# A change to a kernel

A Trainium2 kernel in raw Bass. Each change is traced through the code before it is run; then its result is given, and at the end why.

## The inputs

From the reference program:

~~~python
D_MODEL = 2048
BATCH = 1
SEQ = 512
DEPTH = 2
D_MIX = D_MODEL
BR = D_MIX // 4
CONV_A_WIDTH = 3
ATT_HEADS = 8
ATT_HEAD_DIM = BR // ATT_HEADS
DILATIONS = ((128, 1), (512, 4), (2048, 16))
BLK = 128
REL_BUCKETS = 32
REL_MAX_DIST = 2048
LRU_HEADS = 8
LRU_HEAD_DIM = BR // LRU_HEADS
CONV_C_WIDTH = 4
LRU_C = 8.0
S5_CH = 16
S5_GROUPS = BR // S5_CH
S5_STATE = 64
N_IN = 4 * BR + 4 * BR + 2 * BR + 2 * BR
ALPHA = (2 * DEPTH) ** 0.25
BETA = (8 * DEPTH) ** -0.25
LN_EPS = 1e-5
kernel_name = "hybrid_parallel_conv_dilattn_rglru_s5"
~~~

The reference program's inputs, by name, type and shape:

~~~text
x: float32 [1, 512, 2048]
c: float32 [1, 2048]
rel_bias: float32 [32, 8]
w_ada: float32 [2, 2048, 6144]
b_ada: float32 [2, 6144]
w_in: float32 [2, 2048, 6144]
conv_a: float32 [2, 3, 512]
conv_c: float32 [2, 4, 512]
conv_c_b: float32 [2, 512]
lru_wa: float32 [2, 8, 64, 64]
lru_ba: float32 [2, 512]
lru_wx: float32 [2, 8, 64, 64]
lru_bx: float32 [2, 512]
lru_lambda: float32 [2, 512]
s5_lam_re: float32 [2, 32, 64]
s5_lam_im: float32 [2, 32, 64]
s5_log_dt: float32 [2, 32]
s5_b_re: float32 [2, 32, 64, 16]
s5_b_im: float32 [2, 32, 64, 16]
s5_c_re: float32 [2, 32, 16, 64]
s5_c_im: float32 [2, 32, 16, 64]
s5_d: float32 [2, 512]
s5_w_glu: float32 [2, 512, 512]
s5_b_glu: float32 [2, 512]
w_out: float32 [2, 2048, 2048]
ln_g: float32 [2, 2048]
ln_b: float32 [2, 2048]
~~~

## The kernel

This version passes the check below. Parts that the changes do not touch are left out, as marked.

~~~python
import math
from contextlib import ExitStack
import numpy as np
import concourse.bass as bass
from concourse import mybir
F32 = mybir.dt.float32
F32R = mybir.dt.float32r
I32 = mybir.dt.int32
ALU = mybir.AluOpType
ACT = mybir.ActivationFunctionType
AX_X = mybir.AxisListType.X
P = 128
D = 2048
S = 512
DEPTH = 2
BR = D // 4
KT = D // P
CT = BR // P
ST = S // P
N_IN = 12 * BR
HEADS = 8
HD = BR // HEADS
CH = 16
NS = 64
SQ = 4
TC = P
ALPHA = (2 * DEPTH) ** 0.25
EPS = 1e-5
NEG = -1e30
ROUND = 12582912.0
TWO_PI = 6.2831845
LRU_C = 8.0
GELU_C = math.sqrt(2 / math.pi)
UNITS = ("d_u", "c_x", "q", "k", "v", "c_g", "d_g", "a_c", "a_x", "b_g", "a_g", "a_b")
COLUMN = dict(a_b=0, a_c=1, a_x=2, a_g=3, q=4, k=5, v=6, b_g=7, c_x=8, c_g=9, d_u=10, d_g=11)
HALF = 2 * len(UNITS)
KH = KT // 2
NRAW, NHL = 3, 2
W_OUT = 32
BY_TOKENS = 28
PAIRS_AT = [n for n in range(2, 26) for _ in range(2 if 9 <= n <= 12 or 21 <= n <= 24 else 1)]
OUT_K = (4, 5, 2, 3, 0, 1, 6, 7)
AHEAD_OF_GLU = 6
EARLY_K = [2 * kk + j for kk in OUT_K[:AHEAD_OF_GLU] for j in range(2)]
OP_PLACE = {2 * kk + j: 2 * i + j for i, kk in enumerate(OUT_K) for j in range(2)}
ADA_RING = 4
PRO_RING = 4
PRO_TILES = 2 * KT
EARLY = 4
EARLY_BANK = (5, 6, 0, 1)
EARLY_N = 2 * EARLY
DVE_LO = EARLY_N
KQ = KT // 4
EXTRA_RAW = [sum(n % NRAW == i for n in range(EARLY, EARLY_N)) for i in range(NRAW)]
# ... lines 55 to 65 stand in the diff
ROWS = {}
_n = 0
for _name, _rows in (("conv_a", 12), ("conv_c", 16), ("conv_c_b", 4), ("lru_ba", 4), ("lru_bx", 4),
                     ("lru_lambda", 4), ("s5_d", 4), ("s5_b_glu", 4), ("ln_g", 16), ("ln_b", 16),
                     ("s5_lam_re", 16), ("s5_lam_im", 16)):
    ROWS[_name] = (_n, _rows)
    _n += _rows
N_ROWS = _n
def bucket_of(d):
    if d < 16:
        return d
    return min(31, 16 + int(np.float32(math.log(d / 16) / math.log(128)) * np.float32(16)))
def half_unit(n, first=False):
    if first and n < EARLY:
        return n, 0
    return n // 2, n % 2
def pair_of(n):
    return PAIRS[n % 2], 2 + (n - EARLY) // 2
def unit_end(u, first=False):
    return EARLY + 2 + u // 2 if first and u < EARLY else 2 * u + 1
DRIVE = (((2, 0), (3, 0)), ((4, 1), (7, 0)), ((2, 1), (3, 1)), ((4, 2), (7, 2)))
class Signal:
    def __init__(self, sem, per=0, first=0):
        self.sem, self.per, self.first, self.local = sem, per, first, 0
    def at(self, n, step=0):
        return step * self.per + (self.first + n)
class Line:
    def __init__(self, eng):
        self.eng, self.step, self.last = eng, 0, None
    def __call__(self, ins, sig, n=1):
        ins.then_inc(sig.sem, n)
        sig.local += n
        self.last = sig
        return ins
    def settle(self):
        self.eng.wait_ge(self.last.sem, self.last.at(self.last.local, self.step))
    def enter(self, step, *sigs):
        self.step = step
        for s in sigs:
            s.local = 0
def trunk(nc, A, out):
# ... lines 107 to 109 left out
    with ExitStack() as ctx:
# ... lines 111 to 114 left out
        with ExitStack() as opening_only:
            opening_only.enter_context(nc.sbuf_tensor("op_hi_early", [P, KH, S], F32R))
            pro = opening_only.enter_context(nc.sbuf_tensor("pro", [P, PRO_RING, D], F32))
# ... lines 118 to 127 left out
        ada_in = sb("ada_in", [P, ADA_RING, S])
        ada_acc = sb("ada_acc", [P, 3, S])
        work = sb("work", [P, 20, S])
        with ExitStack() as loop_only:
            def early(name, shape):
                return loop_only.enter_context(nc.sbuf_tensor(name, shape, F32))
            late = early("late", [P, 4, S])
            bias_t = early("bias_t", [P, 2, S])
# ... lines 136 to 166 left out
        u_d, xc, q_t, k_t, v_t = (work[:, i, :] for i in range(5))
        u_swap = work[:, 17, :]
        s5_s = [work[:, 5 + i, :] for i in range(5)]
        s5_cc = s5_s[3][:, 0:256].rearrange("p (i g s) -> p i g s", i=2, g=2)
        s5_raw = s5_s[4][:, 0:256].rearrange("p (i s) -> p i s", i=4)
        w_glu = work[:, 5:9, :]
        v_s = work[:, 10, :].rearrange("p (k d) -> p k d", k=ST)
        prob = work[:, 11:14, :].rearrange("p a b -> p (a b)")
        lru_s = [work[:, 11 + i, :] for i in range(3)]
        p_t = [(work[:, 14, :], work[:, 15, :]), (q_t, k_t)]
        gx = work[:, 16:18, :]
        gt = work[:, 18:20, :]
        silu_d = late[:, :, :]
        ax = xp[:, 3:3 + S]
        gel = s5_s[3]
        glu_w_hi, glu_w_lo = y_round[:, 4:8, :], y_round[:, 0:4, :]
        glu_y_hi, glu_y_lo = y_round[:, 8:12, :], w_lo_x[:, :, :].rearrange("p i (a t) -> p (i a) t", t=S)
        gate_b = work[:, 0:4, :]
        scale_acc = [ada_acc[:, 0, :], ada_acc[:, 1, :], ada_acc[:, 2, :], work[:, 12, :]]
        glu_t = work[:, 14:18, :]
        ln_prev = work[:, 4:12, :].rearrange("p (i a) b -> p i (a b)", i=2)
        ln_last = [v.rearrange("p a b -> p (a b)") for v in (work[:, 14:18, :], ada_in[:, :, :])]
        scaled_pieces = [(t, D // 2 * i, D // 2 * (i + 1)) for t in range(2) for i in range(2)]
        whole_pieces = [(2, 0, D)] + [(3, S * i, S * (i + 1)) for i in range(4)]
        out_hi = [w_hi[:, 0, :], w_hi[:, 1, :], w_hi_x[:, 0, :], w_hi_x[:, 1, :]]
        out_lo = [w_lo[:, 0, :], w_lo[:, 1, :], w_lo_x[:, 0, :], w_lo_x[:, 1, :]]
        def before(n):
            return BY_TOKENS if n == W_OUT - 1 else n + 1 - NHL
        def slot_of(n):
            return {29: 2, 30: 3}.get(n, n % NHL)
        mix = work[:, 13, :]
        scale_sums = work[:, 18, :]
        x_turned = {KH + i: work[:, at, :] for i, at in enumerate((5, 6, 10, 11, 12, 13, 14, 15))}
        hf = work[:, 16:18, :]
        brow = ada_acc[0:HEADS, :, :].rearrange("p a b -> p (a b)")[:, 0:1280].rearrange("p (a b) -> p a b", a=2)
        rows = [late[:, 2 * l, P * l:P * l + 2 * P].rearrange("p (a b) -> p a b", a=2) for l in range(DEPTH)]
        mask_row = late[0:32, 1, P:2 * P]
        dt_row = late[0:16, 1, 2 * P:4 * P]
# ... lines 205 to 214 stand in the diff
        prob_of = [[prob[:, at:at + P * (t + 1)] for t, at in enumerate(P_AT)],
                   [ada_acc[:, 2, 0:P], prob[:, 1280:1536], ada_acc[:, 2, P:S], v_t]]
        TURNS = ((0,), (1, 3), (2,))
        TURN_AT = {0: 0, 1: 0, 3: 3 * P, 2: 0}
        bank = [ctx.enter_context(nc.psum_tensor(f"bank{i}", [P, S], F32)) for i in range(8)]
        const_done = signal("const_done")
        setup_dma = signal("setup_dma")
        row_dma = signal("row_dma")
        turned = signal("turned")
        setup_own = signal("setup_own")
        bias_own = signal("bias_own")
        param_own = signal("param_own")
        setup_dve = signal("setup_dve")
        setup_act = signal("setup_act")
        bias_row = signal("bias_row")
        bias_io = signal("bias_io")
        x_io = signal("x_io")
        out_dma = signal("out_dma")
        pro_in = [signal(f"pro_in{i}") for i in range(PRO_RING)]
        pro_used = signal("pro_used")
        sums_out = signal("sums_out")
        scaled = signal("scaled")
        sum_dma = signal("sum_dma")
        first_lo_done = signal("first_lo_done")
        sums_turned = signal("sums_turned")
        x_kept = signal("x_kept")
        class Layer:
            pass
        layers = []
        in_both = {}
        def both_layers(name, each):
            if name not in in_both:
                in_both[name] = signal(name)
            return Signal(in_both[name].sem, 0, each * len(layers))
        for l in range(DEPTH):
            s, n = Layer(), f"_{l}"
            s.raw_in = [signal(f"raw_in{i}" + n, HALF // NRAW * 16, 0 if l else 16 * EXTRA_RAW[i]) for i in range(NRAW)]
            s.hi_done = signal("hi_done" + n, HALF)
# ... lines 253 to 281 left out
            s.ada_in = [signal(f"ada_in{i}" + n, s.ada // ADA_RING * 16) for i in range(ADA_RING)]
# ... lines 283 to 313 left out
        def state_tiles(ct):
            y_0, y_1 = (y_t[:, bass.ds(ct + 4 * b, 1), :].rearrange("p o t -> p (o t)") for b in (0, 1))
            return [(y_0, y_1), (work[:, 15, :], s5_s[3]), (s5_s[4], k_t), (work[:, 16, :], work[:, 18, :])]
# ... lines 317 to 321 left out
        def _(sp):
            sp.dma_start(c_row, A["c"].rearrange("b (t p) -> (b t) p", p=P)).then_inc(setup_dma.sem, 16)
            sp.dma_start(rel[:, :], A["rel_bias"].rearrange("b h -> h b"),
                         allow_slow_non_contiguous=True).then_inc(setup_dma.sem, 16)
            def raw_load(l, step, n):
                s, (u, half) = layers[l], half_unit(n, l == 0 and step == 0)
                at = step * P + COLUMN[UNITS[u]] * BR
                sp.wait_ge(s.raw_used.sem, s.raw_used.at(n + 1 - NRAW, step))
                if l == 0 and step == 0 and EARLY <= n < EARLY_N:
                    units, quarter = pair_of(n)
                    for i in range(2):
                        at = COLUMN[UNITS[units[i]]] * BR
                        sp.dma_start(raw[:, n % NRAW, S * i:S * (i + 1)].rearrange("p (k n) -> p k n", k=KQ),
                                     w_in_v[0, :, KQ * quarter:KQ * (quarter + 1), at:at + P]).then_inc(s.raw_in[n % NRAW].sem, 16)
                    return
                sp.dma_start(raw[:, n % NRAW, :].rearrange("p (k n) -> p k n", k=KH),
                             w_in_v[l, :, half * KH:(half + 1) * KH, at:at + P])\
                    .then_inc(s.raw_in[n % NRAW].sem, 16)
            def s5_loads(l, step):
                s = layers[l]
                if step:
                    sp.wait_ge(s.c_done.sem, s.c_done.at(SQ, step - 1))
                for i, name in enumerate(("s5_b_re", "s5_b_im")):
                    src = A[name][l].rearrange("(s g) p c -> (g p) s c", g=2)
                    sp.dma_start(s5_raw[:, i, :].rearrange("p (s c) -> p s c", s=SQ),
                                 src[:, step * SQ:(step + 1) * SQ, :]).then_inc(s.s5_in.sem, 16)
                for i, name in enumerate(("s5_c_re", "s5_c_im")):
                    src = A[name][l].rearrange("g c p -> (g c) p")
                    sp.dma_start(s5_raw[:, 2 + i, :], src[step * P:(step + 1) * P, :]).then_inc(s.s5_in.sem, 16)
            RAW_AT = {9: 0, 15: 1, 18: 2, 22: 3, 26: 4, 29: 5, 31: 6}
            def x_load(a, b):
                w = slice(P * a, P * b)
                sp.dma_start(z[:, :, w], x_v[:, :, w]).then_inc(x_io.sem, 16)
            for a in range(PRO_TILES):
                if a == 6:
                    x_load(0, KH)
                if a == 17:
                    s5_loads(0, 0)
                if a in (22, 28):
                    x_load(KH + KQ * (a // 28), KH + KQ * (a // 28 + 1))
                if a in RAW_AT:
                    raw_load(0, 0, RAW_AT[a])
# ... lines 364 to 377 stand in the diff
                def lru_loads(step):
                    if step:
                        sp.wait_ge(s.full[6].sem, s.full[6].at(1, step - 1))
                    for i, name in enumerate(("lru_wa", "lru_wx")):
                        src = A[name][l].rearrange("h i j -> (h i) j")
                        for h in range(2):
                            at = step * P + 64 * h
                            sp.dma_start(lru_w[64 * h:64 * h + 64, i, 64 * h:64 * h + 64], src[at:at + 64, :])\
                                .then_inc(s.mix_in.sem, 16)
                def bias_loads(step):
                    if step:
                        sp.wait_ge(s.to_act.sem, s.to_act.at(2, step - 1))
                    elif l:
                        sp.wait_ge(layers[l - 1].mm_done.sem, layers[l - 1].mm_done.at(W_OUT, CT))
                    for h in range(2):
                        row = bias_rows_d[step * 2 + h, 0, 0:1]
                        src = bass.AP(tensor=bias_rows_d.tensor, offset=row.offset + P - 1,
                                      ap=[[640 - 8, P // 8], [640 - 1, 8], [1, S]])
                        sp.dma_start(bias_t[:, h, :], src).then_inc(s.mix_in.sem, 16)
                def ada_load(a, step, src):
                    sp.wait_ge(s.ada_used.sem, s.ada_used.at(a + 1 - ADA_RING, step))
                    sp.dma_start(ada_in[:, a % ADA_RING, :], src).then_inc(s.ada_in[a % ADA_RING].sem, 16)
                per_place = len(ADA_CHUNKS[l])
                def ada_loads(step, place):
                    for a in range(place * per_place, (place + 1) * per_place):
                        of, part = ADA_CHUNKS[l][a // KT]
                        ada_load(a, step, w_ada_v[of, a % KT, :, step * S + part * P:(step + 1) * S + part * P])
                if l == 0:
                    raw_load(0, 0, EARLY_N - 1)
# ... lines 407 to 420 stand in the diff
                        if step or n >= NRAW:
                            raw_load(l, step, n)
                        if l and step == 0 and n == NRAW - 1:
                            s5_loads(l, 0)
                            lru_loads(0)
                        if l and step == 0 and n == NRAW:
                            for t in range(2, ST):
                                sp.wait_ge(layers[l - 1].xn.sem, t + 1 + t // (ST - 1))
                                sp.dma_start(xn_v[:, t, :], z[:, t, :]).then_inc(x_io.sem, 16)
                        if l and step == 0 and n == NRAW + 1:
                            bias_loads(0)
                        if step < CT - 1:
                            if n == 12:
                                lru_loads(step + 1)
                            if n == 18:
                                bias_loads(step + 1)
                            if n == 22:
                                s5_loads(l, step + 1)
                        for place, at_half in enumerate(FIRST_ADA_AT):
                            if l == 0 and step == 1 and at_half == HALF + n:
                                ada_loads(0, place)
                        for place, at_half in enumerate(FIRST_ADA_AT if first else ADA_AT):
                            if (at_half if first else max(at_half, 2 - step)) == n:
                                ada_loads(step, place)
                def scale_pair(pair):
                    for a in (2 * pair, 2 * pair + 1):
                        at = 16 * P + S * (a // KT)
                        ada_load(a, CT, w_ada_v[l + 1, a % KT, :, at:at + S])
                for n in range(W_OUT):
                    chunk, kk = n // 8, OUT_K[n % 8]
                    sp.wait_ge(s.raw_used.sem, s.raw_used.at(n + 1 - NRAW, CT))
                    sp.dma_start(raw[:, n % NRAW, :].rearrange("p (k n) -> p k n", k=2),
                                 w_out_v[l, :, 2 * kk:2 * kk + 2, chunk * S:(chunk + 1) * S])\
                        .then_inc(s.raw_in[n % NRAW].sem, 16)
                    for pair in range(CT * KT // 2 if l < DEPTH - 1 else 0):
                        if n == (pair if pair < 2 else PAIRS_AT[pair - 2] + NRAW):
                            scale_pair(pair)
                    if n == NRAW - 1:
                        sp.wait_ge(s.step_end.sem, s.step_end.at(0, CT))
# ... lines 460 to 484 left out
                if l < DEPTH - 1:
                    sp.wait_ge(s.raw_used.sem, s.raw_used.at(W_OUT, CT))
                    for n in range(NRAW):
                        raw_load(l + 1, 0, n)
# ... lines 489 to 491 left out
                else:
                    for i, (t, a, b) in enumerate(whole_pieces):
# ... lines 494 to 498 left out
        def _(pool):
# ... lines 500 to 540 left out
            for l, s in enumerate(layers):
# ... lines 542 to 558 left out
            for i, (t, a, b) in enumerate(scaled_pieces):
# ... lines 560 to 562 left out
        def _(act):
# ... lines 564 to 596 left out
            for l, s in enumerate(layers):
# ... lines 598 to 609 left out
                def split_hi_first(n):
                    loads = n // NRAW + 1 + sum(m % NRAW == n % NRAW for m in range(EARLY, n + 1))
# ... lines 612 to 635 left out
                if l == 0:
# ... lines 637 to 640 left out
                    for n in range(NHL, EARLY):
# ... lines 642 to 644 left out
                    split_hi_first(EARLY)
# ... lines 646 to 648 left out
                    split_hi_first(EARLY + 1)
                    for k in range(KH + KQ, KT):
                        keep(k)
                    split_hi_first(EARLY + 2)
# ... lines 653 to 655 left out
                def act_step(ct, first=False, negate_from=0):
                    def unit(name):
                        u = UNITS.index(name)
                        act.wait_ge(s.mm_done.sem, s.mm_done.at(unit_end(u, first) + 1, ct))
                        return bank[EARLY_BANK[u] if first and u < EARLY else u % 2][:, :], s.free[u % 2]
# ... lines 661 to 707 left out
                    def after(name):
                        u = UNITS.index(name)
                        return EARLY_N - 1 + u // 2 if first and u < EARLY else unit_end(u) + 2
# ... lines 711 to 715 left out
                    for n in range(EARLY_N - 1 if first else 2, HALF):
# ... lines 717 to 742 left out
                        if n == EARLY_N + 2 and first:
# ... lines 744 to 746 left out
                        if n == 13:
                            act.wait_ge(s.full[7].sem, s.full[7].at(2, ct))
                            act.wait_ge(s.pv_done.sem, s.pv_done.at(0, ct))
                            act.activation(work[:, 10, :], bank[7][:, :], ACT.Copy).then_inc(s.free[7].sem, 1)
# ... lines 751 to 812 left out
                for t in range(ST):
                    if l < DEPTH - 1 and t == ST - 1:
                        first_hi(layers[l + 1], 0)
                        first_neg(layers[l + 1], 0)
                        first_hi(layers[l + 1], 1)
                        act.wait_ge(s.scale_sum.sem, 1)
                        act.activation(scale_sums, bank[0][:, :], ACT.Copy).then_inc(s.scale_kept.sem, 1)
                    act.wait_ge(s.var.sem, t + 1)
                    act.activation(mv[:, t, 2:3], mv[:, t, 1:2], ACT.Sqrt, bias=consts[:, 1:2], scale=1.0)\
                        .then_inc(s.std.sem, 1)
                    if l < DEPTH - 1 and t == ST - 1:
                        first_neg(layers[l + 1], 1)
                    for i, (of, a, b) in enumerate(scaled_pieces if l == DEPTH - 1 else ()):
                        if of == t:
                            act.wait_ge(s.xn.sem, i + 1)
                            act.activation(z[:, t, a:b], z[:, t, a:b], ACT.Copy, scale=mv[:, t, 3:4]).then_inc(scaled.sem, 1)
        @block.tensor
        def _(pe):
            def turn(out_, in_, sig):
                n = in_.shape[0]
                return pe.transpose(out_, in_, ident[0:n, 0:n]).then_inc(sig.sem, 1)
            pe.sem_inc(layers[0].mm_done.sem, NHL)
            pe.sem_inc(layers[0].hi_used.sem, NHL)
            pe.wait_ge(const_done.sem, 12)
            pe.wait_ge(setup_dma.sem, 32)
            turn(bank[3][:, 0:KT], c_row, turned)
            def turn_parameters():
                pe.wait_ge(row_dma.sem, 16 * 14 * DEPTH)
                for l in range(DEPTH):
                    turn(bank[0][:, N_ROWS * l:N_ROWS * (l + 1)], rows[l][0:N_ROWS, 0, :], turned)
                    turn(bank[1][:, 48 * l:48 * (l + 1)], rows[l][0:48, 1, :], turned)
                turn(bank[5][:, 0:32], mask_row[:, :], turned)
                pe.wait_ge(setup_own.sem, 1)
                for l in range(DEPTH):
                    turn(bank[4][:, 16 * l:16 * (l + 1)], dt_row[:, P * l:P * (l + 1)], turned)
            pe.wait_ge(setup_dve.sem, 2)
            def pro_tile(a):
                begin, end = max(b for b in (0, *PRO_ENDS) if b <= a), min(b for b in PRO_ENDS if b > a)
                loads = a // PRO_RING + 1 + max(0, (a - KT) // PRO_RING + 1)
                pe.wait_ge(pro_in[a % PRO_RING].sem, 16 * loads)
# ... lines 853 to 859 stand in the diff
                    pe.wait_ge(setup_dve.sem, 3)
                else:
                    pe.wait_ge(layers[0].hs.sem, part)
                pe.wait_ge(sums_out.sem, part + 1)
                for j in range(4):
                    mm = pe.transpose(bank[4][:, P * j:P * (j + 1)], cond_sums[:, part % 2, P * j:P * (j + 1)], ident[:, :])
                mm.then_inc(sums_turned.sem, 1)
            for a in range(KT):
                if a == 8:
                    turn_parameters()
                pro_tile(a)
            for l, s in enumerate(layers):
                def lo_ready(n, step):
                    slot = s.lo_in[n % NHL]
                    pe.wait_ge(slot.sem, slot.at(16 * (n // NHL + 1), step))
                def channel(k):
                    if l:
                        to = bank[3 + k % 4]
                        if k >= 4:
                            pe.wait_ge(s.op_hi.sem, k - 3)
                            if k % 2:
                                pe.wait_ge(s.hf_odd.sem, (k - 5) // 2 + 1)
                            else:
                                pe.wait_ge(s.hf_done.sem, (k - 4) // 2 + 1)
                    else:
                        half, i = k // KH, k % KH
                        to = bank[EARLY_TURN[half][i % len(EARLY_TURN[half])]]
                        pe.wait_ge(x_io.sem, 16 * (k // KQ if half else 1))
                        last = k - 3 if half == 0 else KH - 1
                        if half and i >= 2:
                            pe.wait_ge(x_kept.sem, i - 1)
                        elif last >= 0:
                            pe.wait_ge(s.op_hi.sem, last + 1)
                            if last % 2 or half:
                                pe.wait_ge(s.hf_odd.sem, (last + 1) // 2)
                            if last % 2 == 0 or half:
                                pe.wait_ge(s.hf_done.sem, last // 2 + 1)
                        if half == 0 and i == 2:
                            pe.wait_ge(s.hs.sem, 1)
# ... lines 899 to 901 left out
                def early_pass(n, tiles=()):
                    o = bank[EARLY_BANK[n]][:, :]
                    if n == 0:
                        ahead = [k for k in range(2) if EARLY_TURN[0][k] != 2]
                        for k in ahead:
                            channel(k)
                        turn_sums(0)
                        for k in range(len(ahead), 2):
                            channel(k)
                    pe.wait_ge(s.hi_done.sem, s.hi_done.at(n + 1))
                    for k in range(KH):
                        w = slice(P * k, P * (k + 1))
                        if n == 0:
                            pe.wait_ge(s.op_hi.sem, k + 1)
                        pe.matmul(o, w_hi[:, n % NHL, w], op_hi[k], start=k == 0, stop=False)
                        if n == 0:
                            if k == 0:
                                pe.wait_ge(first_lo_done.sem, n + 1)
                            if k + 2 < KH:
                                channel(k + 2)
                            pe.wait_ge(s.op_lo.sem, k + 1)
                        mm = pe.matmul(o, w_hi[:, n % NHL, w], op_lo[k], start=False, stop=False)
                        if k == KH - 1:
                            mm.then_inc(s.hi_used.sem, 1)
                        if n == 0:
                            mm = pe.matmul(o, w_lo[:, n % NHL, w], op_hi[k], start=False, stop=False)
                            if k == 0:
                                mm.then_inc(s.raw_used.sem, 1)
                            if k == KH - 1:
                                mm.then_inc(s.mm_done.sem, 1)
                        beside(n, k, tiles)
                    if n == 0:
                        return
                    pe.wait_ge(first_lo_done.sem, n + 1)
                    for k in range(KH):
                        w = slice(P * k, P * (k + 1))
                        mm = pe.matmul(o, w_lo[:, n % NHL, w], op_hi[k], start=False, stop=False)
                        if k == 0:
                            mm.then_inc(s.raw_used.sem, 1)
                    mm.then_inc(s.mm_done.sem, 1)
                def beside(n, j, tiles):
                    if j in tiles:
# ... lines 944 to 951 stand in the diff
                            for i, u in enumerate(units) for j in range(KQ)]
                def early_pair(n, tiles=()):
                    pe.wait_ge(s.hi_done.sem, s.hi_done.at(n + 1))
                    pe.wait_ge(s.op_hi.sem, KQ * (pair_of(n)[1] + 1))
                    pe.wait_ge(s.op_lo.sem, KQ * (pair_of(n)[1] + 1))
                    for j, (o, w, k) in enumerate(pair_blocks(n)):
                        pe.matmul(o, w_hi[:, n % NHL, w], op_hi[k], start=False, stop=False)
                        mm = pe.matmul(o, w_hi[:, n % NHL, w], op_lo[k], start=False, stop=False)
                        if j == 2 * KQ - 1:
                            mm.then_inc(s.hi_used.sem, 1)
                        beside(n, j, tiles)
                    pe.wait_ge(first_lo_done.sem, n + 1)
                    for j, (o, w, k) in enumerate(pair_blocks(n)):
# ... lines 965 to 972 stand in the diff
                    pe.wait_ge(s.hi_done.sem, s.hi_done.at(n + 1))
                    for j in range(KQ):
                        two = blocks[j], blocks[KQ + j]
                        pe.wait_ge(s.op_hi.sem, two[0][2] + 1)
                        for o, w, k in two:
                            pe.matmul(o, w_hi[:, n % NHL, w], op_hi[k], start=False, stop=False)
                        if j:
                            pe.wait_ge(s.op_lo.sem, two[0][2])
                            for o, w, k in (blocks[j - 1], blocks[KQ + j - 1]):
                                pe.matmul(o, w_hi[:, n % NHL, w], op_lo[k], start=False, stop=False)
                        else:
                            pe.wait_ge(first_lo_done.sem, n + 1)
                        if j < KQ - 1:
                            for i, (o, w, k) in enumerate(two):
                                mm = pe.matmul(o, w_lo[:, n % NHL, w], op_hi[k], start=False, stop=False)
                                if j == 0 and i == 0:
                                    mm.then_inc(s.raw_used.sem, 1)
                    (o_a, w_a, k), (o_b, w_b, _) = two
                    pe.matmul(o_a, w_lo[:, n % NHL, w_a], op_hi[k], start=False, stop=False)
                    pe.wait_ge(s.op_lo.sem, KT)
                    pe.matmul(o_a, w_hi[:, n % NHL, w_a], op_lo[k], start=False, stop=True)
                    pe.matmul(o_b, w_hi[:, n % NHL, w_b], op_lo[k], start=False, stop=False).then_inc(s.hi_used.sem, 1)
                    pe.matmul(o_b, w_lo[:, n % NHL, w_b], op_hi[k], start=False, stop=True).then_inc(s.mm_done.sem, 1)
                def first_unit():
                    pe.wait_ge(layers[l - 1].xn.sem, ST)
                    for k in range(4):
                        pe.transpose(bank[3 + k][:, P * (ST - 1):S], z[:, ST - 1, P * k:P * (k + 1)], ident[:, :])\
                            .then_inc(s.h_bank.sem, 1)
                    pe.wait_ge(layers[l - 1].xn.sem, ST + 1)
                    pe.wait_ge(s.hi_done.sem, s.hi_done.at(2))
                    for k in range(KT):
                        n, j = k // KH, k % KH
                        w = slice(P * j, P * (j + 1))
                        pe.wait_ge(s.op_hi.sem, k + 1)
                        pe.matmul(bank[0][:, :], w_hi[:, n, w], op_hi[k], start=k == 0, stop=False)
                        if j == 0:
                            pe.wait_ge(s.lo_in[n].sem, 16)
                        if k + 4 < KT:
# ... lines 1011 to 1020 left out
                def step(ct, begun=False):
# ... lines 1022 to 1035 left out
                    def s5_drive(q):
# ... lines 1037 to 1041 left out
                        for i, u in enumerate((u_d, u_swap)):
# ... lines 1043 to 1125 left out
                    put(EARLY_N - 2 if first else 3, s5_turn)
                    put(EARLY_N if first else 6, lru_gates)
                    for q, at in enumerate((EARLY_N - 1 if first else 5, EARLY_N - 1 if first else 5, 12, 12)):
                        put(at, s5_drive, q)
                    put(19, s5_outputs)
                    for t, at in enumerate((10, 10, 12, 13)):
                        put(at, scores, t)
                    put(11 if first else 10, v_turn)
                    for g, (at_turn, at_weigh) in enumerate(((16, 18), (18, 20), (20, 22))):
# ... lines 1135 to 1137 left out
                    if first:
                        for n in range(EARLY_N):
                            if n < EARLY:
                                early_pass(n, PRO_AT[n])
                            elif n == EARLY_N - 2:
                                newest_pair(n)
                            else:
                                early_pair(n, PRO_AT[n] if n < len(PRO_AT) else ())
# ... lines 1146 to 1149 left out
                    for n in range(EARLY_N if first else 2 if begun else 0, HALF):
# ... lines 1151 to 1173 left out
                pro_tiles = iter(range(KT, PRO_TILES))
# ... lines 1175 to 1269 left out
        def branch_loop(dve, l, s, line, own, tt, ts, stt, repeat, second_half=None):
            ADD, SUB, MUL = ALU.add, ALU.subtract, ALU.mult
            pr = {name: at for name, (at, _) in ROWS.items()}
            def dve_step(ct, first=False):
# ... lines 1274 to 1279 left out
                def ada(*counts):
                    n = FIRST_ADA[places[0]] if first else counts[l]
                    places[0] += 1
                    for _ in range(n):
# ... lines 1284 to 1286 left out
                        acc, src = ada_acc[:, chunk, :], ada_in[:, a % ADA_RING, :]
                        dve.wait_ge(s.ada_in[a % ADA_RING].sem, s.ada_in[a % ADA_RING].at(16 * (a // ADA_RING + 1), ct))
# ... lines 1289 to 1292 left out
                            ts(acc, src, cond[:, 0:1], MUL).then_inc(s.ada_used.sem, 1)
                def ada_read():
                    dve.wait_ge(s.full[5].sem, s.full[5].at(8, ct))
                    for i, (of, part) in enumerate(ADA_CHUNKS[l]):
                        to = bass.ds(ct * 4 + part, 4)
                        read = tt(ada_t[:, of, to], bank[5][:, 4 * i:4 * i + 4], ada_b[:, of, to], ADD)
                        if i == len(ADA_CHUNKS[l]) - 1:
                            read.then_inc(s.free[5].sem, 1)
                        else:
                            own(read, s.own)
                def col(name, k=0):
                    return par[:, l, bass.ds(ct + (pr[name] + k), 1)]
                def y_out(branch):
                    return y_t[:, bass.ds(ct + 4 * branch, 1), :].rearrange("p o t -> p (o t)")
                dve.wait_ge(s.s5_in.sem, s.s5_in.at(64, ct))
                own(dve.tensor_copy(s5_k[:, :, :], s5c[:, l, :, bass.ds(ct * SQ, SQ)]), s.own)
                for i in range(2):
                    for g in range(2):
                        c_in = s5_raw[:, 2 + i, :]
                        own(ts(s5_cc[:, i, g, :], c_in, mask[:, 2 * i + g:2 * i + g + 1], MUL), s.own)
                t1 = s5_s[2][:, 0:64].rearrange("p (s c) -> p s c", s=SQ)
                t2 = s5_s[2][:, 64:128].rearrange("p (s c) -> p s c", s=SQ)
                b_re, b_im = (s5_raw[:, i, :].rearrange("p (s c) -> p s c", s=SQ) for i in range(2))
                f_re, f_im = repeat(s5_k[:, 2, :], CH), repeat(s5_k[:, 3, :], CH)
                for i, (u_, v_, op) in enumerate(((b_re, b_im, SUB), (b_im, b_re, ADD))):
                    own(tt(t1, u_, f_re, MUL), s.own)
                    own(tt(t2, v_, f_im, MUL), s.own)
                    for g in range(2):
                        h = slice(64 * g, 64 * g + 64)
                        if i == 0:
                            own(tt(s5_bb[h, 0, :, g, :], t1[h], t2[h], op), s.own)
                        else:
                            own(tt(s5_bb[h, 1, 2:4, g, :], t1[h, 0:2, :], t2[h, 0:2, :], op), s.own)
                            own(tt(s5_bb[h, 1, 0:2, g, :], t1[h, 2:4, :], t2[h, 2:4, :], op), s.bb_done if g else s.own)
                turns = rot[:, 0, :, :]
                j_all = j_row[:, :].unsqueeze(1).to_broadcast([P, SQ, TC])
                own(tt(turns, repeat(s5_k[:, 1, :], TC), j_all, MUL), s.own)
                own(ts(rot[:, 1, :, :], turns, ROUND, ADD, ROUND, SUB), s.own)
                own(tt(turns, turns, rot[:, 1, :, :], SUB), s.own)
# ... lines 1332 to 1337 stand in the diff
                if not first:
                    ada(2, 1)
                unit_copied(dve, s, "c_x", ct)
                own(ts(xc, xp[:, 3:3 + S], col("conv_c", 12), MUL, col("conv_c_b"), ADD), s.own)
                for k in (2, 1):
                    own(stt(xc, xp[:, k:k + S], col("conv_c", 4 * k), xc, MUL, ADD), s.own)
                own(stt(xc, xp[:, 0:S], col("conv_c"), xc, MUL, ADD), s.xc_done)
                ada(2, 1)
                w_re, w_im, t_ = (v.rearrange("p (a b) -> p a b", a=4) for v in s5_s[0:3])
                states = state_tiles(ct)
                def turns_of(q):
                    return (rot[:, i, q, :].unsqueeze(1).to_broadcast([P, 4, TC]) for i in (1, 0))
                def s5_in(q):
                    cos, sin = turns_of(q)
                    if q == 0:
                        dve.wait_ge(s.from_act.sem, s.from_act.at(1, ct))
                    banks = [b for b, _ in DRIVE[q]]
                    for b, use in DRIVE[q]:
                        dve.wait_ge(s.full[b].sem, s.full[b].at(use + 1, ct))
                    if q == 3:
                        s.free[7].local += 1
                    bu_re, bu_im = (bank[b][:, :].rearrange("p (a b) -> p a b", a=4) for b in banks)
                    own(tt(w_re, bu_re, cos, MUL), s.own)
                    own(tt(t_, bu_im, sin, MUL), s.own)
                    own(tt(w_re, w_re, t_, ADD), s.own)
                    own(tt(w_im, bu_im, cos, MUL), s.free[banks[1]])
                    own(tt(t_, bu_re, sin, MUL), s.free[banks[0]])
                    own(tt(w_im, w_im, t_, SUB), s.own)
                def s5_scan(q):
                    mag = s5_k[:, 0, q:q + 1].to_broadcast([P, TC])
                    cl, sl = rot[:, 1, q, TC - 1:TC], rot[:, 0, q, TC - 1:TC]
                    for c in range(S // TC):
                        i_re, i_im = (0.0, 0.0) if c == 0 else (carry[:, 1:2], carry[:, 3:4])
                        a, b = (v[:, c * TC:(c + 1) * TC] for v in s5_s[0:2])
                        own(dve.tensor_tensor_scan(a, mag, a, i_re, MUL, ADD), s.own)
                        own(dve.tensor_tensor_scan(b, mag, b, i_im, MUL, ADD), s.own)
                        if c < S // TC - 1:
                            e_re, e_im = a[:, TC - 1:TC], b[:, TC - 1:TC]
                            own(tt(carry[:, 0:1], e_im, sl, MUL), s.own)
# ... lines 1377 to 1388 left out
                def score_max(t):
                    for h in range(2):
# ... lines 1391 to 1397 left out
                        own(dve.tensor_tensor_reduce(prob_of[h][t], bank[b][:, at:at + w], bias_t[:, h, S - w:S], 1.0, -3e38,
# ... lines 1399 to 1488 left out
        def _(dve):
# ... lines 1490 to 1592 left out
            def conditioning(part):
                at = KH + KQ * (part - 1) if part else 0
                dve.wait_ge(pro_used.sem, PRO_ENDS[part])
# ... lines 1596 to 1612 left out
            for l, s in enumerate(layers):
# ... lines 1614 to 1631 left out
                def second_half():
                    first_lo(EARLY + 2)
# ... lines 1634 to 1637 left out
                    first_lo(EARLY + 3)
                if l == 0:
# ... lines 1640 to 1644 left out
                    for n in range(NHL, EARLY):
# ... lines 1646 to 1649 left out
                    for n in range(EARLY, EARLY + 2):
# ... lines 1651 to 1671 left out
                def scale_pair(pair):
                    for a in (2 * pair, 2 * pair + 1):
                        c, k, ring = a // KT, a % KT, s.ada_in[a % ADA_RING]
                        src = ada_in[:, a % ADA_RING, :]
# ... lines 1676 to 1817 left out
~~~

## The check

Each version is built for the chip and then run in the instruction-level simulator with its race detector on. The run must end, and the outputs must be finite and agree with the reference within bounds. A version can fail by a data race, a semaphore race, a deadlock, NaN or inf, wrong values, a read of memory that it has not written, or a refusal by the build. The simulator fills memory that was never written with NaN and refuses most reads of bytes that still belong to an earlier tile. The race detector takes semaphore waits and drains, with what follows from them, as order. Queue order serves between TensorE's matmuls and transposes, except in the row-tile case below; on another engine it does not order a compute instruction's write after an earlier compute instruction's read, whatever the distance. It also counts as data races, when nothing orders them, two engines on one PSUM bank and 32-partition quadrant, reads included; two matmuls from different row tiles of one tiling mode into one bank and quadrant; and two Pool instructions in which different Q7 cores both read or both write the same 16 partitions, the cores being counted from each operand's start partition. A wait on an engine's compute instruction covers its earlier compute instructions. Most reads of SBUF or PSUM bytes last written under another tensor's name are refused, padding included.

## Change 1, to the kernel above

~~~diff
--- before.py
+++ after.py
@@ -55,11 +55,12 @@
 PAIRS = ((0, 1), (2, 3))
 PRO_ENDS = (KT, KT + 8, KT + 16)
 TURNED_AT = {(2, 2): 8, (2, 4): 9, (2, 5): 10, (2, 7): 11, (4, 1): 12, (4, 3): 13, (4, 5): 14, (4, 7): 15}
-PRO_AT = ((1, 3, 6), (1, 3, 5), (0, 3, 7), (0, 5), (0, 5), (0, 3, 6))
+PRO_AT = ((0, 1, 3, 6), (2, 5), (0, 3, 7), (0, 3, 7), (2, 6), (0, 3))
+SUMS_AT = {(2, 6): 1, (5, 6): 2}
 EARLY_TURN = ((3, 7, 4), (3, 7))
 REPLICAS = 24
 ADA_CHUNKS = (((0, 32), (1, 0)), ((1, 32),))
-ADA_AT = (1, 2, 4, 5, 6, 7, 8, 10, 11, 13, 14, 17, 19, 22, 22, 23)
+ADA_AT = (1, 2, 4, 5, 6, 7, 8, 10, 12, 13, 14, 17, 19, 22, 22, 23)
 FIRST_ADA_AT = (0, 0, 9, 9, 10, 11, 12, 13, 15, 16, 21, 21, 23, 23, 24, 24)
 FIRST_ADA = (4, 0, 0, 2, 2, 2, 2, 2, 2, 0, 0, 4, 2, 2, 4, 4)
 OWN_STEPS = (169, 168)
@@ -205,10 +206,12 @@
         j_int = late[:, 2, 0:TC].bitcast(I32)
         tmp = late[:, 3, 0:2 * P].rearrange("p (a l b) -> p a l b", a=8, l=DEPTH)
         pro_ring = [pro[:, i, :] for i in range(PRO_RING)]
-        pro_last = [late[:, :, :].rearrange("p a b -> p (a b)"), pro_ring[1], pro_ring[2],
-                    ada_in[:, :, :].rearrange("p a b -> p (a b)")]
-        def pro_slot(a):
-            return (pro_last if a >= PRO_ENDS[1] else pro_ring)[a % PRO_RING]
+        pro_last = [[late[:, 2 * i:2 * i + 2, :].rearrange("p a b -> p (a b)") for i in range(2)], None, None,
+                    [bias_t[:, :, :].rearrange("p a b -> p (a b)"), work[:, 18:20, :].rearrange("p a b -> p (a b)")]]
+        def pro_half(a, i):
+            if a >= PRO_ENDS[1] and pro_last[a % PRO_RING]:
+                return pro_last[a % PRO_RING][i]
+            return pro_ring[a % PRO_RING][:, 2 * S * i:2 * S * (i + 1)]
         c_row, cond_rep = work[0:KT, 0, 0:P], work[:, 1, :].rearrange("p (k r) -> p k r", k=KT)
         cond_sums = work[:, 2:4, :]
         P_AT = [0, 128, 384, 768]
@@ -364,14 +367,14 @@
                 if a >= PRO_RING:
                     sp.wait_ge(pro_used.sem, a - PRO_RING + 1)
                 if a < KT:
-                    sp.dma_start(pro_slot(a).rearrange("p (i n) -> p i n", i=2),
+                    sp.dma_start(pro_ring[a % PRO_RING].rearrange("p (i n) -> p i n", i=2),
                                  w_ada_v[0, a, :, 0:2 * D].rearrange("p (i n) -> p i n", i=2)[:, :, 0:D // 2])\
                         .then_inc(pro_in[a % PRO_RING].sem, 16)
                 else:
                     quarter, k = a // 8, 2 * (a % 8)
                     w = slice(quarter * D // 4, (quarter + 1) * D // 4)
                     for i in range(2):
-                        sp.dma_start(pro_slot(a)[:, 2 * S * i:2 * S * (i + 1)].rearrange("p (i n) -> p i n", i=2),
+                        sp.dma_start(pro_half(a, i).rearrange("p (i n) -> p i n", i=2),
                                      w_ada_v[0, k + i, :, 0:2 * D].rearrange("p (i n) -> p i n", i=2)[:, :, w])\
                             .then_inc(pro_in[a % PRO_RING].sem, 16)
             for l, s in enumerate(layers):
@@ -407,14 +410,14 @@
                     sp.wait_ge(bias_row.sem, 1)
                     sp.dma_start(bias_rows_d, brow[:, 0, :].unsqueeze(1).to_broadcast([HEADS, REPLICAS, 640]))\
                         .then_inc(bias_io.sem, 16)
-                    lru_loads(0)
-                    raw_load(0, 0, EARLY_N)
-                    sp.wait_ge(bias_io.sem, 16)
-                    bias_loads(0)
-                    sp.wait_ge(pro_used.sem, PRO_TILES)
                     for place, at_half in enumerate(FIRST_ADA_AT):
                         if at_half == 0:
                             ada_loads(0, place)
+                    raw_load(0, 0, EARLY_N)
+                    lru_loads(0)
+                    sp.wait_ge(bias_io.sem, 16)
+                    sp.wait_ge(pro_used.sem, PRO_TILES)
+                    bias_loads(0)
                 for step in range(CT):
                     first = l == 0 and step == 0
                     for n in range(EARLY_N + 1 if first else 0, HALF):
@@ -853,7 +856,7 @@
                 for g in range(4):
                     k = a if a < KT else 2 * (a % 8) + g // 2
                     mm = pe.matmul(bank[2][32 * g:32 * g + 32, :], cond_rep[:, k, :],
-                                   pro_slot(a)[:, S * g:S * (g + 1)], start=a == begin, stop=a == end - 1)
+                                   pro_half(a, g // 2)[:, S * (g % 2):S * (g % 2 + 1)], start=a == begin, stop=a == end - 1)
                 mm.then_inc(pro_used.sem, 1)
             def turn_sums(part):
                 if part == 0:
@@ -944,8 +947,8 @@
                         pro_tile(next(pro_tiles))
                     if (n, j) in TURNED_AT:
                         channel(TURNED_AT[n, j])
-                    if (n, j) == (2, 6):
-                        turn_sums(1)
+                    if (n, j) in SUMS_AT:
+                        turn_sums(SUMS_AT[n, j])
                 def pair_blocks(n):
                     units, quarter = pair_of(n)
                     return [(bank[EARLY_BANK[u]][:, :], slice(P * (KQ * i + j), P * (KQ * i + j + 1)), KQ * quarter + j)
@@ -965,8 +968,6 @@
                         mm = pe.matmul(o, w_lo[:, n % NHL, w], op_hi[k], start=False, stop=k == KT - 1)
                         if j == 0:
                             mm.then_inc(s.raw_used.sem, 1)
-                        if n == EARLY + 1 and j == 4:
-                            turn_sums(2)
                     mm.then_inc(s.mm_done.sem, 1)
                 def newest_pair(n):
                     blocks = pair_blocks(n)
@@ -1332,6 +1333,7 @@
                 own(stt(rot[:, 1, :, :], turns, -1.0, turns, MUL, ALU.max), s.to_act)
                 if first:
                     second_half()
+                    dve.wait_ge(bias_io.sem, 16)
                 ada(2, 1)
                 ada(2, 1)
                 ada(2, 1)
~~~

### Trace

**Step 1. Hunks in order.**
- Constants: `PRO_AT` respaced, `SUMS_AT` added, one `ADA_AT` entry moved from 11 to 12.
- `pro_last`/`pro_half`: from tile 24 on, slot 0 stays in `late`. Slot 3 leaves `ada_in` for `bias_t` (half 0) and `work[:, 18:20, :]` (half 1).
- SP prologue loads: destinations go through `pro_ring` or `pro_half`.
- SP opening: the first `ada_loads` move up, `lru_loads(0)` falls behind `raw_load(0, 0, EARLY_N)`, and `bias_loads(0)` falls behind `pro_used`.
- PE: the operand is `pro_half(a, g // 2)`. `turn_sums(2)` moves from the low loop of pass 5 to `beside(5, 6)` (bank 4).
- DVE: `bias_io` wait after `second_half()`.

**Step 2. Tile count and bank 2.** `pro_tiles = iter(range(KT, PRO_TILES))` gives 16 tiles. The new rows hold 4+2+3+3+2+2 = 16, the old ones 3+3+3+2+2+3 = 16. `PRO_ENDS` is (16, 24, 32). The first eight tiles end at (2,3). `turn_sums(1)` at (2,6) waits for `sums_out` 2, and tile 24 restarts bank 2 at (2,7), after it. Tile 31 runs at (5,3), so `turn_sums(2)` at (5,6) follows the last tile.

Can tile 16, now at (0,0), overwrite bank 2 early? `turn_sums(0)` runs before the loop and waits for `sums_out` 1. In addition `channel(2)`, before `beside(0, 0)`, has `if half == 0 and i == 2: pe.wait_ge(s.hs.sem, 1)`. The restart therefore sits behind the first conditioning.

**Step 3. Layout of the halves.** Each half is [P, 1024]. The DMA views it as (2, 512), and `w` is D//4 = 512 wide. PE reads `pro_half(a, g // 2)[:, S * (g % 2):S * (g % 2 + 1)]`: g = 0, 1 give half 0 at 0 and 512, g = 2, 3 give half 1. With `pro_ring` this equals the former `S * g`. For a = 27, half 0 is `bias_t` (2 × 512) and half 1 is work rows 18 and 19, contiguous. For a = 25, entry 1 is `None`, so the ring is used. Writer and reader use the same tensor name, and an SBUF moving operand is legal.

**Step 4. Does the SP prologue loop deadlock with the new spacing?** `raw_load(n)` waits for `raw_used` n-2.
- a = 22 (raw 3) needs 1: given at pass 0, k = 0, before any tile beside it.
- a = 26 (raw 4) needs 2: low loop of pass 1, after tiles 16 to 21, all loaded before.
- a = 29 (raw 5) needs 3: low loop of pass 2, after tile 24, loaded.
- a = 31 (raw 6) needs 4: low loop of pass 3, after tile 27, now at (3,7). Load 27 needs `pro_used` 24, reached at (2,3), and precedes the a = 29 wait.

Load 31 needs `pro_used` 28, reached in pass 3; tile 31 comes at (5,3). The x loads at a = 22 and 28 precede channels 8 at (2,2) and 12 at (4,1). No cycle appears.

**Step 5. Does `turn_sums(2)` in the high loop wait on something that pass 5 must still give?** It needs `hs` 2 and `sums_out` 3, the latter after `pro_used` 32. The lines that place `conditioning(2)` on DVE are left out. The old position was inside pass 5's low loop, before its `mm_done`; the new one is also before pass 5's `hi_used` and `raw_used`.

`first_lo(6)`, which opens `second_half()`, works on slot 0 (6 % 2), last used by pass 4. Raw 6 needs `raw_used` 4, and raw 7 needs 5, from pass 4. `raw_load(8)` needs 6, but nothing printed on DVE before the third conditioning needs load 8. No printed dependency leads back to pass 5. In bank 4 the second sums are protected by the `hs` wait, and the s5 work at place 6 comes behind `newest_pair`'s `op_hi` waits.

**Step 6. The moved `ada_loads`.** Two places with two chunks each give a = 0 to 3, one per ring slot; `ada_used` targets are at most 0. `ada_in` no longer holds prologue tiles, so dropping the `pro_used` wait exposes no PE read there.

Another wait is also lost: the loads used to follow `sp.wait_ge(bias_io.sem, 16)`, which kept DVE's first write of `ada_acc` behind the DMA that reads `brow`, a view of `ada_acc`. `FIRST_ADA[0]` is 4, so the first `ada` call writes it. The added `dve.wait_ge(bias_io.sem, 16)` stands immediately before that call and waits for the one store's full 16, which the Trainium skill says is the only value meaning that a DMA has finished. The store is issued after `bias_row`, ahead of `ada_loads`, so the wait can be met.

**Step 7. `bias_t` against its later contents.** Tiles 27 and 31 are read from it by PE. `bias_loads(0)` now follows `sp.wait_ge(pro_used.sem, PRO_TILES)`, with 32 reached only after tile 31's last matmul. The first write, at a = 27, comes after `pro_used` 24. Setup use of `bias_t` before then would be in left-out lines; the printed scratch views lie in `late`, `ada_acc` and low `work` rows.

**Step 8. Work rows 18 and 19.** Printed opening users of `work` are rows 0 to 3, `hf` at 16 and 17, `x_turned` at 5, 6 and 10 to 15, and the s5 scratch at 7 to 9. None touches 18 or 19. Later users are `gt`, the s5 states and `scale_sums`. The states need `s5_in`, hence drives, which PE issues after pass 5. `gt`'s writers are not printed; the gate units are index 5 and above, behind `mm_done` of passes past 8, which covers the earlier tile matmuls.

**Step 9. `lru_loads(0)` later.** It now follows `raw_used` 6, from the start of pass 5's low loop. The gates are put at `EARLY_N` = 8, and nothing printed needs `lru_w` earlier. `mix_in` still receives the lru loads before the bias loads, with the same totals.

**Step 10. `ADA_AT` 11 to 12.** Place 8 is now loaded after `lru_loads(step + 1)`, which waits for `full[6]`. SP reaches n = 12 only when `raw_used` is 10, by which time PE has passed the gates at place 6. These need `xc_done`, after four `ada` calls whose loads come by n = 5. Place 8's own ring wait (a = 16, 17 need `ada_used` 13, 14) concerns places up to 6, loaded at n = 8. The chain moves forward; place 9 at 13 keeps the order.

**Step 11. Weighing.** No fault follows from the printed lines. The riskiest new accesses are the early `ada_acc` write, closed by the new `bias_io` wait, and `bias_t` as a tile buffer, closed by the moved `pro_used` wait. The remainder is unseen setup use of `bias_t` or rows 18 and 19, and the unseen DVE order around the third conditioning. The forecast is a pass.

Verdict before the run: it passes the check (chance of passing: 79 in 100).

### Result

The version passed the check. It also gave the right result on a Trainium2 chip.

## Why change 1 passed

A near version failed with a data race:

~~~text
RaceCondition: Single-core race (core 0)
WRITE(ada_acc) without proper synchronization with prior op READ(ada_acc) that updates bias_io to 16, but this WRITE only waited on bias_io >= 0. The prior op is SDMA packets on HWDGE queue of SP (qSPDynamicHW) engines 0,1,2,3,4,5,6,7 (#74 on engine 0).
Prior Instruction I-168 :  SP DMACopy wait:S[bias_row]>=1 out=[dt.float32@bias_rows_scratch_set:[[640, 192], [1, 1], [1, 640]]] in=[dt.float32@ada_acc_set:[[1536, 8], [0, 24], [1, 640]]] queue=qSPDynamicHW mode=Copy oob_is_err=True cce_op=AluOpType.bypass single_packet=False ant_dge_precooked=False  update:S[bias_io]+=16
[cut]
~~~

From that version to this one:

~~~diff
--- before.py
+++ after.py
@@ -408,11 +408,11 @@
                 if l == 0:
                     raw_load(0, 0, EARLY_N - 1)
+                    sp.wait_ge(bias_row.sem, 1)
+                    sp.dma_start(bias_rows_d, brow[:, 0, :].unsqueeze(1).to_broadcast([HEADS, REPLICAS, 640]))\
+                        .then_inc(bias_io.sem, 16)
                     for place, at_half in enumerate(FIRST_ADA_AT):
                         if at_half == 0:
                             ada_loads(0, place)
                     raw_load(0, 0, EARLY_N)
-                    sp.wait_ge(bias_row.sem, 1)
-                    sp.dma_start(bias_rows_d, brow[:, 0, :].unsqueeze(1).to_broadcast([HEADS, REPLICAS, 640]))\
-                        .then_inc(bias_io.sem, 16)
                     lru_loads(0)
                     sp.wait_ge(bias_io.sem, 16)
@@ -1334,4 +1334,5 @@
                 if first:
                     second_half()
+                    dve.wait_ge(bias_io.sem, 16)
                 ada(2, 1)
                 ada(2, 1)
~~~

The weak place is `ada_acc`. `brow` is a view of it, and the DMA into `bias_rows_d` reads columns 0 to 639 of eight partitions. The `ada` calls write chunk views `ada_acc[:, chunk, :]`, 512 columns each, so chunks 0 and 1 overlap that read; the four loads of the first call (a = 0 to 3) belong to the first chunk, by `ADA_CHUNKS[l][a // KT]`.

In the original kernel SP ran `sp.wait_ge(bias_io.sem, 16)` before the first `ada_loads`, and DVE waits for `s.ada_in`. That chain held the write behind the finished read. The change moves `ada_loads` ahead of that wait.

What replaces the chain is `dve.wait_ge(bias_io.sem, 16)` after `second_half()`, directly before the first `ada(2, 1)`. The store is issued after `bias_row`, ahead of `ada_loads` and of `raw_load(0, 0, EARLY_N)`.

The near version had no DVE wait and issued the store after both. Its message names a write of `ada_acc` that "only waited on bias_io >= 0" against the store's read, I-168. The writer's line is cut; it is likely DVE's first write in `ada`, since the only wait on `bias_io` that the repair adds is DVE's. The rule comes from the message and the check: a compute write needs a wait, or what follows from one, that covers an SP DMA's earlier read of the same bytes. The Trainium skill's DMA page adds that only the full 16 means that a DMA has finished. No run of the DVE wait with the near version's store position is shown.

The trace in hindsight. The forecast was right. Step 6 looked at the place where the near version reports its fault: it saw that `ada_loads` move ahead of the `bias_io` wait, and that the added DVE wait holds the write of `ada_acc` behind the store's read.



Steps 5, 7 and 8 rested partly on left-out lines: where DVE runs `conditioning(2)`, setup use of `bias_t`, and the writers of `gt`. The pass shows no deadlock, race or refused read there in the simulated run; the right result on the chip is separate evidence for that run only.

To carry over. When loads are moved ahead of a semaphore wait on the issuing queue, list each consumer that was ordered by that wait only through the loads' own semaphore. It is safe if its engine now waits for the DMA's full count (16 where it is the only DMA on its semaphore), or is held behind such a wait by another chain, before it overwrites the buffer that the DMA reads.
